# A change to a kernel

A Trainium2 kernel in raw Bass. Each change is traced through the code before it is run; then its result is given, and at the end why.

## The inputs

From the reference program:

~~~python
D_MODEL = 1024
BATCH = 1
SEQ = 256
DEPTH = 2
N_MIXERS = 2
N_A_LAYERS = (DEPTH + 1) // 2
N_B_LAYERS = DEPTH // 2
ATT_HEADS = 16
ATT_KV_HEADS = 4
HEAD_DIM = D_MODEL // ATT_HEADS
GROUP = ATT_HEADS // ATT_KV_HEADS
IDX_HEADS = 8
IDX_DIM = 64
TOPK_MAX = 256
Q_BLOCK = 128
ROPE_THETA = 10000.0
Q_COLS = ATT_HEADS * HEAD_DIM
KV_COLS = ATT_KV_HEADS * HEAD_DIM
IQ_COLS = IDX_HEADS * IDX_DIM
IK_COLS = IDX_DIM
IW_COLS = IDX_HEADS
IN_COLS = Q_COLS + 2 * KV_COLS + IQ_COLS + IK_COLS + IW_COLS
RWKV_HEAD = 64
RWKV_HEADS = D_MODEL // RWKV_HEAD
DECAY_LORA = 64
ICL_LORA = 64
GATE_LORA = 160
LNX_EPS = 64e-5
D_FF = 4 * D_MODEL
NORM_EPS = 1e-6
N_MIXERS_2 = 4
CONV_WIDTH = 3
CONV_DIM = D_MODEL
DIL_WINDOWS = (128, 512, 2048)
DIL_RATES = (1, 4, 16)
DIL_HEADS = 8
DIL_HEAD_DIM = D_MODEL // DIL_HEADS
DIL_DIM = DIL_HEADS * DIL_HEAD_DIM
SWA_HALF = 128
SWA_Q_HEADS = 16
SWA_KV_HEADS = 4
SWA_HEAD_DIM = 64
SWA_DIM = SWA_Q_HEADS * SWA_HEAD_DIM
DIFF_HEADS = 8
def setup_inputs(seed=0):
    out = dict(first_inputs(seed))
    for name, value in second_inputs(seed + 1).items():
        if name != "x":
            out[name + "_2"] = value
    return out
def setup_inputs(seed=0):
    import zlib
    import numpy as np
    out = dict(_drawn_inputs(seed))
    spreads = {}
    factors = {'rwkv_w1': 8.0,
     'rwkv_w2': 8.0,
     'rwkv_a0': 3.184,
     'rwkv_a1': 3.501,
     'rwkv_a2': 3.645,
     'rwkv_k_k': 4.519,
     'rwkv_k_a': 4.311,
     'rwkv_r_k': 3.441,
     'rwkv_lnx_w': 7.426,
     'rwkv_lnx_b': 7.47,
     'norm_g_2': 5.55,
     'final_g_2': 2.829}
    for name, (base, spread) in spreads.items():
        noise = np.random.default_rng([zlib.crc32(name.encode()), seed]).standard_normal(out[name].shape)
        drawn = base * np.exp(spread * noise) if base else spread * noise
        out[name] = __import__('jax').numpy.asarray(drawn.astype(out[name].dtype))
    for name, factor in factors.items():
        out[name] = (out[name] * factor).astype(out[name].dtype)
    return out
~~~

## The kernel

This version passes the check below. Parts that the changes do not touch are left out, as marked.

~~~python
from contextlib import ExitStack
import numpy as np
import concourse.bass as bass
from concourse import mybir
F32 = mybir.dt.float32
F32R = mybir.dt.float32r
BF16 = mybir.dt.bfloat16
ACT = mybir.ActivationFunctionType
ALU = mybir.AluOpType
AX = mybir.AxisListType
P = 128
SEQ = 256
TILES = SEQ // P
# ... lines 14 to 20 left out
BLOCK = 512
PER_BLOCK = 4
RING = 4
HEADS, KV_HEADS, HD = 16, 4, 64
GROUP = HEADS // KV_HEADS
IDX_HEADS = 8
TOPK = SEQ // 4
Q_COLS = HEADS * HD
KV_COLS = KV_HEADS * HD
IQ_COLS = IDX_HEADS * HD
# ... lines 31 to 34 left out
OFF_IW = OFF_IK + HD
IDX_SCALE = IDX_HEADS ** -0.5 * HD ** -0.5
# ... lines 37 to 49 left out
DIL_HEADS, DIL_HD, DIL_GROUPS = 8, 128, 3
DIL_RATES, DIL_HALF = (1, 4, 16), (64, 64, 64)
STREAM = {}
_at = 0
for _name, _blocks in (("dsa", 4), ("dsa_out", 2), ("mlp0", 16), ("rkv", 6), ("rwkv_out", 2), ("mlp1", 16),
                       ("conv", 8), ("conv_out", 2), ("dil", 16), ("dil_out", 2)):
    STREAM[_name] = _at
# ... lines 57 to 69 left out
def shape_constants():
    p = np.arange(P)
    t = np.arange(SEQ)
    ident = np.eye(P, dtype=np.float32)
# ... lines 74 to 84 left out
            head_of[h * RN:(h + 1) * RN, par, 2 * par + h] = 1.0
            for s in range(2):
                rows_of[:, s, par, h * RN:(h + 1) * RN] = (in_half == 32 * s + 2 * par + h)[:, None]
# ... lines 88 to 93 stand in the diff
        "own_mask": -(strict & block16).astype(np.float32),
        "cross_mask": -cross_mask.astype(np.float32),
        "key_mask": -strict.astype(np.float32),
# ... lines 97 to 111 left out
    parts_bf = {"ident_bf": ident, "causal": causal, "dil_mask": dil}
    return parts, parts_bf
def program(nc, A, out):
    parts, parts_bf = shape_constants()
    with ExitStack() as keep:
        def sem(name):
            return keep.enter_context(nc.semaphore(name))
# ... lines 119 to 121 left out
        bank = [keep.enter_context(nc.psum_tensor(f"bank{b}", [P, BLOCK], F32)) for b in range(8)]
# ... lines 123 to 142 left out
        const = sb("const", [P, n_const])
# ... lines 144 to 154 left out
        view, at = {}, 0
        for name, v in parts.items():
            n = int(np.prod(v.shape[1:]))
            view[name] = const[:, at:at + n]
            at += n
        at = 0
        for name, v in parts_bf.items():
            n = int(np.prod(v.shape[1:]))
            view[name] = const_bf[:, at:at + n]
            at += n
# ... lines 165 to 170 stand in the diff
        causal = view["causal"].rearrange("p (i s) -> p i s", i=TILES)
        dil_mask = view["dil_mask"].rearrange("p (i s) -> p i s", i=TILES)
        minus_unit, own_mask, key_mask, read_mask, head_ones = (view[n] for n in ("minus_unit", "own_mask", "key_mask", "read_mask", "head_ones"))
        cross_mask = view["cross_mask"].rearrange("p (m t) -> p m t", m=2)
        head_of = view["head_of"].rearrange("p (a h) -> p a h", a=2)
        rows_of = view["rows_of"].rearrange("p (s a m) -> p s a m", s=2, a=2)
# ... lines 177 to 191 left out
        def dsa_plan(t):
            return dict(
                qT=t("qT", [P, HEADS // 2, SEQ]), kT=t("kT", [P, KV_HEADS, SEQ]),
# ... lines 195 to 197 left out
                xs=t("xs", [P, 2, BLOCK]), rot=t("rot", [P, 2, BLOCK]),
# ... lines 199 to 203 left out
                w_idx=t("w_idx", [P, KT, 2 * HD + IDX_HEADS]),
# ... lines 205 to 236 left out
        def dil_plan(t):
            return dict(qk=t("qk", [P, 2 * DIL_GROUPS * DIL_HEADS, SEQ]), v=t("v_dil", [P, TILES, D]),
                        z=t("z_dil", [P, TILES, D]), xs=t("xs_d", [P, 2, BLOCK]), rot=t("rot_d", [P, 2, BLOCK]))
# ... lines 240 to 244 left out
        S = scope(dsa_plan)
# ... lines 246 to 272 left out
        diag_ready, sums_full, mid_total, mid_rooted = sem("diag_ready"), sem("sums_full"), sem("mid_total"), sem("mid_rooted")
        turned, f_ready = sem("turned"), sem("f_ready")
        act_hi_ready, act_lo_ready = sem("act_hi_ready"), sem("act_lo_ready")
# ... lines 276 to 281 stand in the diff
        p_scaled, p_scaled_act, first_full, first_hi, first_lo = (sem(n) for n in ("p_scaled", "p_scaled_act", "first_values", "first_values_hi", "first_values_lo"))
        pT_full, pT_ready, pT_ready_act, o_full, rden_ready, o_ready = (sem(n) for n in ("pT_full", "pT_ready", "pT_ready_act", "o_full", "rden_ready", "o_ready"))
        mod_loaded, mod_scaled, mod_used = ([sem(f"mod_{w}{n}") for n in range(3)] for w in ("loaded", "scaled", "used"))
# ... lines 285 to 331 left out
        def turned_units(u):
            return u + max(0, u - KV_HEADS)
        turned_before = turned_units(TILES * KV_HEADS)
        def values_full(u):
            return (first_full, turned)[u // KV_HEADS], u + 1
        def values_hi(u):
            return (first_hi, act_hi_ready)[u // KV_HEADS], u + 1
        def values_lo(u):
            return (first_lo, act_lo_ready)[u // KV_HEADS], u + 1
        def values_at(u):
            n = u % KV_HEADS
            return slice(None), slice(2 * n, 2 * n + 2), TOKENS[u // KV_HEADS]
# ... lines 344 to 420 left out
        def _(pool):
# ... lines 422 to 430 left out
            def modulation(l):
# ... lines 432 to 435 left out
                def take(n, k):
# ... lines 437 to 440 left out
                    else:
                        pool.tensor_tensor(total, total, part, ALU.add).then_inc(mod_used[n], 1)
# ... lines 443 to 466 left out
            def centre_values(half):
                at = slice(4 * half, 4 * half + 4)
                for h, rows in enumerate((slice(RN, P), slice(0, RN))):
                    v = R["uv"][rows, at, :, h, :].rearrange("p a c n -> p (a c) n")
                    mean = R["v_mean"][rows, at, :].rearrange("p a c -> p (a c)").unsqueeze(2).broadcast_to([RN, 4 * CHUNKS, RN])
                    pool.tensor_tensor(v, v, mean, ALU.add).then_inc(v_centred, 1)
# ... lines 473 to 495 left out
            def rwkv():
# ... lines 497 to 522 left out
                for b, u in ((0, 0), (2, 0), (1, 1), (3, 1)):
                    at = slice(2 * b, 2 * b + 2)
                    pool.wait_ge(bonus_taken, 2 * u + b // 2 + 1)
                    for pair in (2 * b, 2 * b + 1):
                        moved = pool.tensor_scalar(mixer["vT"][:, pair, :], mixer["vT"][:, pair, :], LNX_B[:, pair:pair + 1], None, ALU.add)
# ... lines 528 to 558 left out
        def _(act):
            def split_hi(base, k, it=None, turn=8):
# ... lines 561 to 565 left out
                act.activation(w_hi[:, slot, :], raw[:, slot, :], ACT.Copy).then_inc(hi_ready, 1)
# ... lines 567 to 581 left out
            def round_f(f, first=0, last=4):
                for b in range(first, last):
                    act.wait_ge(f_ready, 4 * f + b + 1)
                    act.activation(act_hi[0][:, 2 * b:2 * b + 2, :], act_f[:, 2 * b:2 * b + 2, :], ACT.Copy).then_inc(act_hi_ready, 1)
            def round_turned(n):
                for b in range(4):
                    act.wait_ge(turned, 4 * n + b + 1)
                    act.activation(act_hi[0][:, 2 * b:2 * b + 2, :].rearrange("p k t -> p (k t)"), bank[4 + b][:, :], ACT.Copy).then_inc(act_hi_ready, 1)
            def rope_move(r, k, src, xs, rot, n, half):
                if not isinstance(r, int) or r >= 2:
                    act.wait_ge(rope_done, r - 1)
                slot = k % 2
                act.activation(xs[:, slot, 0:n], src, ACT.Copy)
                for first in range(0, P, half):
                    to = first + half if (first // half) % 2 == 0 else first - half
                    mv = act.activation(rot[to:to + half, slot, 0:n], src[first:first + half, :], ACT.Copy)
                mv.then_inc(rope_x, 1)
            def init():
                act.dma_start(const[:, 0:P], A["const"][:, 0:P]).then_inc(ident_loaded, 16)
                act.dma_start(pcol[:, :], A["params"]).then_inc(params_loaded, 16)
                act.dma_start(S["w_idx"][:, :, :], A["w_idx"]).then_inc(idx_w_loaded, 16)
                for i in range(TILES):
                    square_row(i, x_loaded, 16 * TILES)
                early, early_bf = P + 2 * SEQ, P + TILES * SEQ
                act.dma_start(const[:, P:early], A["const"][:, P:early]).then_inc(const_loaded, 16)
                act.dma_start(const_bf[:, 0:early_bf], A["const_bf"][:, 0:early_bf]).then_inc(const_loaded, 16)
# ... lines 608 to 614 stand in the diff
                for l in range(2):
                    act.dma_start(gate[:, l, :], A["b_mod_2"][l, 2 * D:3 * D].partition_broadcast(P)).then_inc(gate_loaded, 16)
            def dsa():
# ... lines 618 to 623 stand in the diff
                for q in range(2, PER_BLOCK):
                    split_hi(base, q)
                act.wait_ge(idx_proj, 1)
                rope_bank(0, 4, SEQ)
                act.wait_ge(idx_proj, 2)
                act.activation(S["wi"][:, :, :], bank[5][:, 0:TILES * IDX_HEADS].rearrange("p (i h) -> p i h", i=TILES),
                               ACT.Copy, scale=IDX_SCALE).then_inc(wi_ready, 1)
                split_block(base, 4)
                act.wait_ge(granule_used, base + 4)
                rope_bank(1, 0)
                rope_bank(2, 1)
# ... lines 635 to 644 left out
                rope_bank(3, 2)
                act.activation(S["v"][:, :, :], bank[3][:, :].rearrange("p (i n) -> p i n", i=TILES), ACT.Copy).then_inc(v_ready, 1)
                for n in range(4, 8):
                    relu_scores(n)
                act.wait_ge(rope_done, 4)
                for n in range(KV_HEADS):
                    for half in range(2):
                        mv = act.activation(S["kT"][half * HD:(half + 1) * HD, n, :],
                                            S["k_rot"][(n % 2) * HD:(n % 2 + 1) * HD, n // 2, :], ACT.Copy)
                mv.then_inc(k_spread, 1)
                split_block(base, 12)
                act.wait_ge(granule_used, base + 12)
                rope_bank(4, 0)
# ... lines 658 to 664 stand in the diff
                    slot = u % 2
                    act.wait_ge(nb_ready, u + 1)
                    if u >= 2:
# ... lines 668 to 670 left out
                    w = seen(u // KV_HEADS)
                    for c in range(GROUP):
                        j, e = c // 2, c % 2
                        ex = act.activation(S["p"][:, slot, c, 0:w], bank[2 * slot + e][:, j * w:(j + 1) * w], ACT.Exp,
                                            bias=S["nb"][:, slot, 2 * e + j:2 * e + j + 1], scale=HD ** -0.5,
                                            accum_out=S["den"][:, slot, c:c + 1])
                    ex.then_inc(p_ready, 1)
                def weigh(u):
                    slot = u % 2
                    act.wait_ge(rden_ready, u + 1)
                    for c in range(2, GROUP):
                        p = S["p"][:, slot, c, 0:seen(u // KV_HEADS)]
                        weighed = act.activation(p, p, ACT.Copy, scale=S["rden"][:, slot, c:c + 1])
                    weighed.then_inc(p_scaled_act, 1)
                def round_values(u):
                    act.wait_ge(*values_full(u))
                    act.activation(act_hi[0][values_at(u)], bank[6 + u % 2][:, 0:SEQ].rearrange("p (j q) -> p j q", j=2), ACT.Copy).then_inc(values_hi(u)[0], 1)
                def copy_pT(u):
                    act.wait_ge(pT_full, turned_units(u + 1))
                    if u >= 2:
                        act.wait_ge(*values_full(u - 2))
# ... lines 692 to 699 stand in the diff
                    if u >= KV_HEADS:
                        copy_pT(u)
                    if u < PER_BLOCK:
                        split_hi(STREAM["dsa_out"], u)
                round_values(units - 1)
                split_block(STREAM["dsa_out"], 4)
            def mlp(l):
# ... lines 707 to 725 left out
                def round_mid(it, slot):
                    for b in range(2):
                        act.wait_ge(up_sq, it * 2 + (done + b + 1))
                        act.activation(M["hi"][:, slot, 2 * b:2 * b + 2, :], M["sq"][:, b, :].rearrange("p (k t) -> p k t", k=2), ACT.Copy).then_inc(mid_hi, 1)
                def scale_mod(k):
                    for n in range(3):
# ... lines 732 to 735 left out
                        act.activation(M["mod_w"][:, n, :], M["mod_w"][:, n, :], ACT.Copy,
# ... lines 737 to 760 left out
            def rwkv_in():
                base = STREAM["rkv"]
                def round_mix(j, parts=range(4)):
                    for b in parts:
                        act.wait_ge(mixed, 4 * TO_SPLIT[j] + b + 1)
                        act.activation(act_hi[j % 2][:, 2 * b:2 * b + 2, :], MIXED[TO_SPLIT[j]][:, 2 * b:2 * b + 2, :], ACT.Copy).then_inc(mix_hi, 1)
                def leave(n):
                    act.wait_ge(granule_used, base + PER_BLOCK * (n + 1))
                    c, half = n // 2, n % 2
                    for j in range(2):
                        src = bank[2 * half + j][:, :]
                        if c < 2:
                            at = 4 * half + 2 * j
                            dst, src = R["k" if c == 0 else "rr"][:, at:at + 2, :], src.rearrange("p (k t) -> p k t", k=2)
                            act.activation(dst, src, ACT.Copy).then_inc(rkv_copied, 1)
                        else:
                            for par in range(2):
                                of = src[par * CHUNK:(par + 1) * CHUNK, :].rearrange("p (a h v) -> p a h v", h=2, v=RN)
                                for h, rows in enumerate((slice(CHUNK, P), slice(0, CHUNK))):
                                    mv = act.activation(R["uv"][rows, 4 * half:4 * half + 4, 2 * j + par, h, :], of[:, :, h, :], ACT.Copy)
# ... lines 781 to 823 left out
                act.activation(R["mid"][LORA:P, :], bank[4][LORA:P, 0:SEQ], ACT.Copy).then_inc(mid_ready, 1)
# ... lines 825 to 847 left out
                for b in range(4):
                    act.wait_ge(glora_full, b + 1)
                    act.activation(glora[:, 2 * b:2 * b + 2, :], bank[b][:, :].rearrange("p (k t) -> p k t", k=2), ACT.Copy).then_inc(glora_ready, 1)
                decays(1)
            def decays(half):
# ... lines 853 to 859 left out
                act.activation(R["pc"][:, at, :], R["cum"][:, at, :].rearrange("p a (c t) -> p a c t", c=CHUNKS)[:, :, :, CHUNK - 1], ACT.Copy).then_inc(decay_ready, 1)
# ... lines 861 to 863 left out
            def rwkv_mid():
                for b in range(4):
                    act.wait_ge(vT_full, b + 1)
                    act.activation(mixer["vT"][:, 2 * b:2 * b + 2, :], bank[4 + b][:, :].rearrange("p (k t) -> p k t", k=2), ACT.Copy).then_inc(vT_ready, 1)
            def scan_loop():
# ... lines 869 to 874 left out
                for it in range(SCAN_TURNS):
# ... lines 876 to 880 left out
                    for u in range(2):
                        product(u, it, "square")
                        act.wait_ge(sc_dve[u], at_dve(it, "square_t"))
                        act.activation(scan[u]["n"][:, :, :], tiles(4 * u + 1), ACT.Copy).then_inc(sc_act[u], 1)
                    for u in range(2):
                        product(u, it, "fourth")
                        act.wait_ge(sc_dve[u], at_dve(it, "fourth_t"))
                        act.activation(scan[u]["n"][:, :, :], tiles(4 * u), ACT.Copy).then_inc(sc_act[u], 1)
                    for u in range(2):
                        product(u, it, "eighth")
                        act.activation(scan[u]["m"][:, :, :], tiles(4 * u), ACT.Copy).then_inc(sc_act[u], 1)
                    for u in range(2):
                        product(u, it, "kept")
                        act.activation(scan[u]["aw"][:, :, 0, :], tiles(4 * u + 2), ACT.Copy).then_inc(sc_act[u], 1)
                    for u in range(2):
                        product(u, it, "half")
                        act.activation(scan[u]["n"][:, :, :], tiles(4 * u), ACT.Copy).then_inc(sc_act[u], 1)
                    for u in range(2):
                        product(u, it, "taken")
                        act.activation(scan[u]["aw"][:, :, 1, :], tiles(4 * u + 3), ACT.Copy).then_inc(sc_act[u], 1)
                    for u in range(2):
                        product(u, it, "whole")
                        act.activation(scan[u]["n"][:, :, :], tiles(4 * u), ACT.Copy).then_inc(sc_act[u], 1)
# ... lines 904 to 907 left out
                    for u in range(2):
# ... lines 909 to 913 left out
                        act.activation(scan[u]["keys"][:, 0:4, :], pairs_of(4 * u + 2)[:, :, 0, :], ACT.Copy).then_inc(sc_act[u], 1)
                    for u in range(2):
# ... lines 916 to 922 left out
                        act.activation(R["y"][:, pair:pair + 2, :, :].rearrange("p a c t -> p (a c) t"), tiles(4 * u), ACT.Copy).then_inc(sc_act[u], 1)
            def rwkv_out():
# ... lines 925 to 932 left out
                def round_out(j):
                    at = (slice(None), FOURS[j % 2], TOKENS[j // 2])
                    act.wait_ge(mixed, 24 + j + 1)
                    act.activation(act_hi[0][at], act_f[at], ACT.Copy).then_inc(mix_hi, 1)
# ... lines 937 to 948 left out
            def conv():
# ... lines 950 to 973 left out
                for half in range(2):
# ... lines 975 to 993 left out
                    for j in range(2):
                        act.wait_ge(conv_y, 2 * half + j + 1)
                        dst = slice(4 * half + 2 * j, 4 * half + 2 * j + 2)
                        act.activation(act_hi[1][:, dst, :], two(C["y"], j), ACT.Copy).then_inc(act_hi_ready, 1)
                split_block(STREAM["conv_out"], 4)
            def dilated():
# ... lines 1000 to 1017 left out
                for n in range(4):
# ... lines 1019 to 1023 left out
                    for i in range(TILES):
                        dst = L["z" if n < 2 else "v"][:, i, n % 2 * BLOCK:(n % 2 + 1) * BLOCK]
                        act.activation(dst, bank[2 * (n % 2) + i][:, :], ACT.Silu if n < 2 else ACT.Copy).then_inc(vz_copied, 1)
                    if n == 1:
                        act.activation(warm[2], c_col[:, 0:1], ACT.Exp)
                units = DIL_HEADS * TILES
# ... lines 1030 to 1036 left out
                def copy_pT(u):
# ... lines 1038 to 1040 left out
                    act.activation(LA["pT"][:, u % 2, :, :], bank[4 + u % 2][:, 0:SEQ].rearrange("p (s t) -> p s t", s=TILES), ACT.Copy).then_inc(pT_ready_act, 1)
# ... lines 1042 to 1067 left out
        def _(dve):
            def split_lo(base, k, it=None, turn=8):
                g, slot = number(base, k, it, turn), (base + k) % RING
                dve.wait_ge(hi_ready, g + 1)
                dve.tensor_tensor(w_lo[:, slot, :], raw[:, slot, :], w_hi[:, slot, :].bitcast(F32), ALU.subtract).then_inc(lo_ready, 1)
# ... lines 1073 to 1075 left out
            def spread_rstd(n, i):
                dve.wait_ge(rstd_ready, TILES * n + i + 1)
                dve.tensor_scalar(diag[:, i, :], ident, rstd[:, i:i + 1], None, ALU.mult).then_inc(diag_ready, 1)
            def total_sum(i, count):
                dve.wait_ge(squared, count)
                dve.tensor_scalar(total[:, i:i + 1], sum1[:, i:i + 1], sum0[:, i:i + 1], EPS, ALU.add, ALU.add).then_inc(sums_full, 1)
            def mid_totals(i):
                dve.wait_ge(squared, (15, 17)[i])
                dve.tensor_scalar(mid_sum[:, i:i + 1], sum1[:, i:i + 1], sum0[:, i:i + 1], EPS, ALU.add, ALU.add).then_inc(mid_total, 1)
                dve.wait_ge(mid_total, i + 1)
                dve.tensor_scalar(mid_rest[:, i:i + 1], mid_sum[:, i:i + 1], EPS, gained0[:, i:i + 1], ALU.mult, ALU.add).then_inc(rstd_step, 1)
                dve.wait_ge(squared, (16, 18)[i])
                dve.wait_ge(rstd_step, i + 1)
                dve.tensor_tensor(total[:, i:i + 1], gained1[:, i:i + 1], mid_rest[:, i:i + 1], ALU.add).then_inc(sums_full, 1)
# ... lines 1090 to 1122 left out
            def rope_sum(r, k, dst, xs, rot, table, n):
                slot, groups = k % 2, n // SEQ
                def tab(a):
                    return table[:, a:a + 1, :].broadcast_to([P, groups, SEQ])
                def grp(t):
                    return t[:, slot, 0:n].rearrange("p (g t) -> p g t", g=groups)
                dve.wait_ge(rope_x, r + 1)
                dve.tensor_tensor(dst, grp(xs), tab(0), ALU.mult)
                dve.tensor_tensor(grp(rot), grp(rot), tab(1), ALU.mult).then_inc(rope_step, 1)
                dve.wait_ge(rope_step, r + 1)
                dve.tensor_tensor(dst, dst, grp(rot), ALU.add).then_inc(rope_done, 1)
# ... lines 1134 to 1136 left out
            def add_tile(name, n, i, l=None, tmp=None):
# ... lines 1138 to 1150 left out
                dve.tensor_tensor(to, to, src, ALU.add).then_inc(x_updated, 1)
# ... lines 1152 to 1159 left out
            def dsa():
                base = STREAM["dsa"]
                def rope(r, dst, n=BLOCK):
                    rope_sum(r, r, dst, S["xs"], S["rot"], rope64, n)
                dve.wait_ge(ident_loaded, 16)
                for i in range(TILES):
                    dve.wait_ge(squared, i + 1)
                    dve.tensor_scalar(total[:, i:i + 1], sum1[:, i:i + 1], EPS, None, ALU.add).then_inc(sums_full, 1)
# ... lines 1168 to 1176 left out
                dve.tensor_scalar(less_k_a[:, :], K_A, -1.0, 1.0, ALU.mult, ALU.add).then_inc(less_ready, 1)
                rope(0, S["ki_rot"][:, :].unsqueeze(1), SEQ)
                split_block(base, 4)
                rope(1, S["qiT"][:, 0:2, :])
                rope(2, S["qiT"][:, 2:4, :])
                split_block(base, 8)
                rope(3, S["k_rot"][:, :, :])
                dve.wait_ge(wi_ready, 1)
                score = [S["score"][:, i, 0:seen(i)] for i in range(TILES)]
                for m in range(TILES * IDX_HEADS):
# ... lines 1187 to 1193 left out
                    dve.scalar_tensor_tensor(score[i], relu, S["wi"][:, i, head:head + 1], score[i] if h else causal[:, i, 0:seen(i)],
                                             ALU.mult, ALU.add).then_inc(scored, 1)
                step = 0
                dve.wait_ge(scored, 16)
                for turn in range(TOPK // 8):
# ... lines 1199 to 1207 left out
                    if turn % 2:
                        split_lo(base, 12 + turn // 2)
                for i in range(TILES):
# ... lines 1211 to 1213 left out
                    dve.tensor_tensor(S["bias"][:, i, 0:seen(i)], score[i], causal[:, i, 0:seen(i)], ALU.add).then_inc(selected, 1)
                for r in range(2):
                    rope(4 + r, S["qT"][:, 2 * r:2 * r + 2, :])
                units = TILES * KV_HEADS
                def maxima(u):
                    slot = u % 2
                    dve.wait_ge(s_full, u + 1)
                    if u >= 2:
                        dve.wait_ge(p_ready, u - 1)
                    for j in range(2):
                        mx = dve.tensor_reduce(S["mx"][:, slot, 2 * j:2 * j + 2], bank[2 * slot + j][:, 0:2 * seen(u // KV_HEADS)]
                                               .rearrange("p (e t) -> p e t", e=2), AX.X, ALU.max)
                    mx.then_inc(max_ready, 1)
                    dve.wait_ge(max_ready, u + 1)
                    dve.tensor_scalar(S["nb"][:, slot, :], S["mx"][:, slot, :], -HD ** -0.5, None, ALU.mult).then_inc(nb_ready, 1)
                def weigh(u):
                    slot = u % 2
                    dve.wait_ge(p_ready, u + 1)
                    if u >= 2:
                        dve.wait_ge(p_scaled_act, u - 1)
                    dve.reciprocal(S["rden"][:, slot, :], S["den"][:, slot, :]).then_inc(rden_ready, 1)
                    dve.wait_ge(rden_ready, u + 1)
                    w = seen(u // KV_HEADS)
                    p = S["p"][:, slot, 0:2, 0:w]
                    dve.tensor_tensor(p, p, S["rden"][:, slot, 0:2].unsqueeze(2).broadcast_to([P, 2, w]), ALU.mult).then_inc(p_scaled, 1)
# ... lines 1239 to 1242 left out
                    dve.tensor_copy(S["pT"][:, u % 2, 0, :], bank[4][:, :]).then_inc(pT_ready, 1)
                def rest_values(u):
                    dve.wait_ge(*values_hi(u))
# ... lines 1246 to 1263 stand in the diff
            def mlp(l, following):
                base, done = STREAM[f"mlp{l}"], 2 * FF_STEPS * l
# ... lines 1266 to 1274 left out
                def step(it):
                    split_block(base, 4, it)
                    split_lo(base, 8, it)
                    rest_mid(it, 0)
                    for q in range(1, PER_BLOCK):
                        split_lo(base, 8 + q, it)
# ... lines 1281 to 1284 left out
                split_lo(base, 4 + 8 * last)
                rest_mid(last, 1)
                for q in range(1, PER_BLOCK):
                    split_lo(base, 4 + 8 * last + q)
                dve.wait_ge(squared, 4 + 6 * l)
                dve.tensor_scalar(square_sum, sum1, EPS, None, ALU.add).then_inc(square_step, 1)
# ... lines 1291 to 1293 left out
                def add_down(i, n):
                    to = X[:, i, HALVES[n]]
                    dve.scalar_tensor_tensor(to, bank[2 + 2 * i + n][:, :], square_rstd[:, i:i + 1], to, ALU.mult, ALU.add).then_inc(x_updated, 1)
# ... lines 1297 to 1322 left out
                split_lo(STREAM[following], 0)
            def modulation(l):
                dve.wait_ge(mod_full, 4 * l + 2)
                dve.tensor_tensor(mod_col[:, l, :], bank[1][:, 0:2 * KT], B_MOD[l], ALU.add).then_inc(mod_ready, 1)
            def mod_gain(l):
                dve.wait_ge(mod_ready, 4 * l + 1)
                dve.scalar_tensor_tensor(gain[:, l, :], mod_col[:, l, KT:2 * KT], 1.0, NORM2[l], ALU.add, ALU.mult).then_inc(mod_ready, 1)
            def gate_rows(l, banks=(5, 3)):
                dve.wait_ge(gate_loaded, 32)
                for n, b in enumerate(banks):
                    dve.wait_ge(mod_full, 4 * l + 3 + n)
                    to = gate[:, l, n * BLOCK:(n + 1) * BLOCK]
                    dve.tensor_tensor(to, to, bank[b][:, :], ALU.add).then_inc(mod_ready, 1)
            halves = (slice(0, RN), slice(RN, P))
            def rwkv_in():
# ... lines 1338 to 1398 left out
                dve.tensor_tensor(R["raw_kk"], R["k"][:, :, :], K_K.unsqueeze(2).broadcast_to([P, PAIRS, SEQ]), ALU.mult).then_inc(kk_made, 1)
# ... lines 1400 to 1428 left out
            def means(half):
                dve.wait_ge(rkv_copied, 10 + 2 * half)
                at = slice(4 * half, 4 * half + 4)
                for h, rows in enumerate((slice(RN, P), slice(0, RN))):
                    dve.tensor_reduce(R["v_mean"][rows, at, :].rearrange("p a c -> p (a c)"),
                                      R["uv"][rows, at, :, h, :].rearrange("p a c n -> p (a c) n"), AX.X, ALU.add).then_inc(v_step, 1)
# ... lines 1435 to 1452 left out
            def scan_loop():
# ... lines 1454 to 1459 left out
                for it in range(SCAN_TURNS):
# ... lines 1461 to 1464 left out
                    def grow(u, name):
                        product(u, name)
                        q = scan[u]["q"][:, :, :]
                        dve.tensor_tensor(q, q, tiles(4 * u + 1), ALU.add).then_inc(sc_dve[u], 1)
                    for u in range(2):
# ... lines 1470 to 1477 left out
                        dve.tensor_tensor(q, n, all_tiles(unit), ALU.add).then_inc(sc_dve[u], 1)
# ... lines 1479 to 1526 left out
                    for u in range(2):
# ... lines 1528 to 1533 left out
                        dve.tensor_tensor(r, r, bank[4 * u + 1][:, 0:6 * CHUNK].rearrange("p (a t) -> p a t", a=2), ALU.add).then_inc(sc_dve[u], 1)
                        product(u, "flow")
                        dve.tensor_tensor(R["kk"][:, at, CHUNK:3 * CHUNK].rearrange("p a (c t) -> p a c t", c=2),
                                          bank[4 * u + 2][:, 0:4 * CHUNK].rearrange("p (a c t) -> p a c t", a=2, c=2),
                                          unit.unsqueeze(1).unsqueeze(1).broadcast_to([P, 2, 2, RN]), ALU.add).then_inc(sc_dve[u], 1)
                        dve.tensor_tensor(R["g"][:, at, 0:3, :], bank[4 * u + 3][:, 0:6 * CHUNK].rearrange("p (a c t) -> p a c t", a=2, c=3),
                                          R["pc"][:, at, 0:3].unsqueeze(3).broadcast_to([P, 2, 3, RN]), ALU.mult).then_inc(sc_dve[u], 1)
            def rwkv_out():
# ... lines 1542 to 1544 left out
                def add_y(c):
                    dve.wait_ge(y_full, c)
                    dve.tensor_tensor(Y[:, :, c, :], Y[:, :, c, :], rows(2 + c % 2), ALU.add).then_inc(y_ready, 1)
# ... lines 1548 to 1552 left out
                for c in range(1, CHUNKS - 1):
                    dve.wait_ge(chain_full, c)
                    st = state[:, c - 1, :, :]
                    dve.tensor_tensor(st, rows(c - 1), R["pc"][:, :, c:c + 1].broadcast_to([P, PAIRS, RN]), ALU.mult).then_inc(chain_scaled, 1)
                    dve.wait_ge(chain_scaled, c)
                    dve.tensor_tensor(st, st, G[:, :, c, :], ALU.add).then_inc(chain_ready, 1)
                    add_y(c)
                def variance(half):
                    at = TOKENS[half]
                    dve.wait_ge(var_full, half + 1)
                    dve.tensor_scalar(per_head[:, at], bank[6 + half][:, at], 1.0 / RN, LNX_EPS, ALU.mult, ALU.add).then_inc(sums_ready, 1)
# ... lines 1564 to 1568 left out
                def offset_out(j):
                    at = (slice(None), FOURS[j % 2], TOKENS[j // 2])
                    dve.wait_ge(out_step, j + 1)
                    dve.tensor_tensor(act_f[at], act_f[at], mixer["vT"][at], ALU.add).then_inc(mixed, 1)
# ... lines 1573 to 1664 left out
            def dilated():
# ... lines 1666 to 1677 left out
                units = DIL_HEADS * TILES
                def maxima(u):
                    slot = u % 2
                    dve.wait_ge(s_full, 8 + u + 1)
                    if u >= 2:
                        dve.wait_ge(p_ready, 8 + u - 1)
                    dve.tensor_reduce(LA["mx"][:, slot:slot + 1], bank[u % 4][:, :], AX.X, ALU.max).then_inc(max_ready, 1)
                    dve.wait_ge(max_ready, 8 + u + 1)
                    dve.tensor_scalar(LA["nb"][:, slot:slot + 1], LA["mx"][:, slot:slot + 1], -DIL_HD ** -0.5, None, ALU.mult).then_inc(nb_ready, 1)
                def join(u):
# ... lines 1688 to 1691 left out
                    dve.tensor_tensor(own, own, LA["p"][:, slot, SEQ:SEQ + P], ALU.add).then_inc(probs_sum, 1)
                    dve.reciprocal(LA["rden"][:, slot:slot + 1], LA["den"][:, slot:slot + 1])
                    dve.wait_ge(probs_sum, 2 * u + 1)
                    dve.tensor_tensor(own, own, LA["p"][:, slot, SEQ + P:SEQ + 2 * P], ALU.add).then_inc(probs_sum, 1)
# ... lines 1696 to 1734 left out
        def _(pe):
# ... lines 1736 to 1832 left out
            def dsa():
# ... lines 1834 to 1843 left out
                for kt in range(KT):
                    mm = pe.matmul(bank[4][:, 0:SEQ], S["w_idx"][:, kt, 0:2 * HD], act_f[:, kt, :], start=kt == 0, stop=kt == KT - 1)
                mm.then_inc(idx_proj, 1)
                for i in range(TILES):
                    for kt in range(KT):
                        mm = pe.matmul(bank[5][:, i * IDX_HEADS:(i + 1) * IDX_HEADS], act_f[:, kt, i * P:(i + 1) * P],
                                       S["w_idx"][:, kt, 2 * HD:], start=kt == 0, stop=kt == KT - 1)
# ... lines 1851 to 1869 left out
                pe.wait_ge(rope_done, 3)
                for step in range(4):
# ... lines 1872 to 1874 left out
                    for j in range(2):
                        for e in range(2):
                            rows = slice(e * HD, (e + 1) * HD)
# ... lines 1878 to 1883 left out
                units = TILES * KV_HEADS
                def logits(u):
                    i, n, slot = u // KV_HEADS, u % KV_HEADS, u % 2
                    if u >= 2:
                        pe.wait_ge(p_ready, u - 1)
                    w = seen(i)
                    if i == 0:
                        pe.wait_ge(rope_done, 5 + n)
                    for e in range(2):
                        dst = bank[2 * slot + e][:, 0:2 * w].rearrange("p (j s) -> p j s", j=2)
                        pe.matmul(dst, ident_bf, S["bias"][:, i:i + 1, 0:w].broadcast_to([P, 2, w]), start=True, stop=False, skip_group_check=True)
                    for j in range(2):
                        for e in range(2):
                            rows = slice(e * HD, (e + 1) * HD)
                            mm = pe.matmul(bank[2 * slot + e][:, j * w:(j + 1) * w], S["qT"][rows, 2 * n + j, i * P:(i + 1) * P],
                                           S["kT"][rows, n, 0:w], start=False, stop=True, skip_group_check=True)
                    mm.then_inc(s_full, 1)
                def turn_probs(u):
# ... lines 1902 to 1905 left out
                    if u > KV_HEADS:
                        pe.wait_ge(pT_ready_act, u - KV_HEADS)
                    for s in range(u // KV_HEADS + 1):
                        for c in range(GROUP):
                            mm = pe.transpose(bank[4 + s][:, c * P:(c + 1) * P], S["p"][:, u % 2, c, s * P:(s + 1) * P], ident)
                        mm.then_inc(pT_full, 1)
# ... lines 1912 to 1919 stand in the diff
                        pe.wait_ge(*values_lo(u - 2))
                    for s in range(u // KV_HEADS + 1):
                        heads = S["pT"][:, slot, s, :].rearrange("p (j e q) -> p j e q", j=2, e=2)
                        for e in range(2):
                            mm = pe.matmul(bank[6 + slot][e * HD:(e + 1) * HD, 0:SEQ], S["v"][:, s, n * HD:(n + 1) * HD], heads[:, :, e, :],
                                           start=s == 0, stop=s == u // KV_HEADS)
                    mm.then_inc(values_full(u)[0], 1)
                pe.wait_ge(rope_x, 6)
                pe.wait_ge(v_ready, 1)
                pe.wait_ge(k_spread, 1)
# ... lines 1930 to 1937 stand in the diff
                    turn_probs(u)
                values(units - 1)
                out_linear("dsa_out", 1, following=0)
# ... lines 1941 to 2312 left out
            def dilated():
# ... lines 2314 to 2317 left out
                with pe.Fori(0, 6) as it:
                    for n in range(2):
                        pe.wait_ge(rope_x, it * 4 + (6 + 2 * n))
# ... lines 2321 to 2325 left out
                for n in range(4):
                    if n < 2:
                        pe.wait_ge(rope_x, 30 + 2 * n)
# ... lines 2329 to 2331 left out
                units = DIL_HEADS * TILES
                def logits(u):
                    h, i, scores = u // TILES, u % TILES, bank[u % 4]
                    if u >= 4:
                        pe.wait_ge(p_ready, 8 + u - 3)
                    pe.matmul(scores[:, :], ident_bf, dil_mask[:, i, :], start=True, stop=False, skip_group_check=True)
                    for g, keys, first in dil_keys(i):
                        q, n = g * DIL_HEADS + h, keys.stop - keys.start
                        mm = pe.matmul(scores[:, first:first + n], L["qk"][:, q, i * P:(i + 1) * P],
                                       L["qk"][:, DIL_GROUPS * DIL_HEADS + q, keys], start=False, stop=True, skip_group_check=True)
                    mm.then_inc(s_full, 1)
                def turn_probs(u):
                    pe.wait_ge(probs_sum, 2 * u + 2)
                    if u >= 2:
                        pe.wait_ge(pT_ready_act, KV_HEADS + u - 1)
# ... lines 2347 to 2349 left out
                def values(u):
                    h, slot = u // TILES, u % 2
                    pe.wait_ge(pT_ready_act, KV_HEADS + u + 1)
# ... lines 2353 to 2358 left out
                pe.wait_ge(rope_done, 32)
# ... lines 2360 to 2369 left out
                pe.wait_ge(o_ready, units)
# ... lines 2371 to 2406 left out
~~~

## The check

Each version is built for the chip and then run in the instruction-level simulator with its race detector on. The run must end, and the outputs must be finite and agree with the reference within bounds. A version can fail by a data race, a semaphore race, a deadlock, NaN or inf, wrong values, a read of memory that it has not written, or a refusal by the build. The simulator fills memory that was never written with NaN and refuses most reads of bytes that still belong to an earlier tile.

## Change 1, to the kernel above

~~~diff
--- before.py
+++ after.py
@@ -88,6 +88,7 @@
     parts = {
         "ident": ident,
         "rope64": rope_rows(HD, P),
+        "swap": ident[p // HD * HD + (p + HD // 2) % HD],
         "rope128": rope_rows(DIL_HD, P)[:, :, dil_order()],
         "unit": (row == col).astype(np.float32),
         "minus_unit": -(row == col).astype(np.float32),
@@ -165,6 +166,7 @@
         sum0, sum1, total, rstd, mid_sum, mid_rest, gained0, gained1, mid_rstd, square_sum, square_rstd = (stat[:, 2 * n:2 * n + 2] for n in range(11))
         warm = [stat[:, 22:23], stat[:, 23:24], stat[:, 24:25]]
         diag = per_head[:, :].rearrange("p (i t) -> p i t", i=TILES)
+        swap = view["swap"]
         ident, ident_bf, ones, unit = view["ident"], view["ident_bf"], view["ones"], view["unit"]
         rope64 = view["rope64"].rearrange("p (a t) -> p a t", a=2)
         rope128 = view["rope128"].rearrange("p (a t) -> p a t", a=2)
@@ -276,6 +278,7 @@
         x_updated, x_step = sem("x_updated"), sem("x_step")
         idx_proj = sem("idx_proj")
         rope_x, rope_step, rope_done = sem("rope_x"), sem("rope_step"), sem("rope_done")
+        rope_turned = sem("rope_turned")
         k_spread, v_ready, wi_ready = sem("k_spread"), sem("v_ready"), sem("wi_ready")
         idx_full, idx_relu, scored, top_step, selected = (sem(n) for n in ("idx_full", "idx_relu", "scored", "top_step", "selected"))
         s_full, max_ready, nb_ready, p_ready = sem("s_full"), sem("max_ready"), sem("nb_ready"), sem("p_ready")
@@ -608,7 +611,7 @@
                 act.wait_ge(params_loaded, 16)
                 act.activation(c_col[:, :], COND, ACT.Silu).then_inc(cond_ready, 1)
             def late_loads():
-                early, early_bf = P + 2 * SEQ, P + TILES * SEQ
+                early, early_bf = 2 * P + 2 * SEQ, P + TILES * SEQ
                 act.dma_start(const[:, early:n_const], A["const"][:, early:n_const]).then_inc(const_rest_loaded, 16)
                 act.dma_start(const_bf[:, early_bf:n_const_bf], A["const_bf"][:, early_bf:n_const_bf]).then_inc(const_rest_loaded, 16)
                 act.dma_start(scale_row[:, :], A["final_norm"].partition_broadcast(P)).then_inc(scale_loaded, 16)
@@ -618,6 +621,9 @@
                 base = STREAM["dsa"]
                 def rope_bank(r, b, n=BLOCK):
                     rope_move(r, r, bank[b][:, 0:n], S["xs"], S["rot"], n, HD // 2)
+                def rope_copy(r, b):
+                    act.wait_ge(rope_done, r - 1)
+                    act.activation(S["xs"][:, r % 2, :], bank[b][:, :], ACT.Copy).then_inc(rope_x, 1)
                 for q in range(2):
                     split_hi(base, q)
                 round_f(0)
@@ -658,7 +664,8 @@
                 rope_bank(5, 1)
                 act.activation(warm[0], c_col[:, 0:1], ACT.Exp)
                 act.wait_ge(granule_used, base + 16)
-                rope_bank(6, 6)
+                rope_copy(6, 6)
+                rope_copy(7, 7)
                 late_loads()
                 units = TILES * KV_HEADS
                 def exps(u):
@@ -692,8 +699,6 @@
                     act.activation(S["pT"][:, u % 2, 1, :], bank[5][:, :], ACT.Copy).then_inc(pT_ready_act, 1)
                 for u in range(units):
                     exps(u)
-                    if u == 0:
-                        rope_bank(7, 7)
                     weigh(u)
                     if u >= 1:
                         round_values(u - 1)
@@ -1246,18 +1251,31 @@
                     at = values_at(u)
                     dve.tensor_tensor(act_lo[0][at], bank[6 + u % 2][:, 0:SEQ].rearrange("p (j q) -> p j q", j=2),
                                       act_hi[0][at].bitcast(F32), ALU.subtract).then_inc(values_lo(u)[0], 1)
+                def turned_rope(r, dst):
+                    xs, rot = S["xs"][:, r % 2, :], S["rot"][:, r % 2, :]
+                    def pairs(t):
+                        return t.rearrange("p (g t) -> p g t", g=2)
+                    def tab(a):
+                        return rope64[:, a:a + 1, :].broadcast_to([P, 2, SEQ])
+                    dve.wait_ge(rope_x, r + 1)
+                    dve.tensor_tensor(dst, pairs(xs), tab(0), ALU.mult)
+                    dve.wait_ge(rope_turned, r - 5)
+                    dve.tensor_tensor(pairs(rot), pairs(bank[r][:, :]), tab(1), ALU.mult).then_inc(rope_step, 1)
+                    dve.wait_ge(rope_step, r + 1)
+                    dve.tensor_tensor(dst, dst, pairs(rot), ALU.add).then_inc(rope_done, 1)
                 maxima(0)
+                maxima(1)
                 for u in range(units):
+                    weigh(u)
+                    if u and u + 1 < units:
+                        maxima(u + 1)
                     if u < 2:
-                        rope(6 + u, S["qT"][:, 4 + 2 * u:6 + 2 * u, :])
-                    weigh(u)
-                    if u + 1 < units:
-                        maxima(u + 1)
+                        turned_rope(6 + u, S["qT"][:, 4 + 2 * u:6 + 2 * u, :])
                     if u >= 1:
                         rest_values(u - 1)
                     copy_pT(u)
-                    if u < PER_BLOCK:
-                        split_lo(STREAM["dsa_out"], u)
+                    if u >= KV_HEADS:
+                        split_lo(STREAM["dsa_out"], u - KV_HEADS)
                 rest_values(units - 1)
                 split_block(STREAM["dsa_out"], 4)
                 take_out("dsa_out", "mlp0")
@@ -1912,8 +1930,8 @@
                 def values(u):
                     n, slot = u % KV_HEADS, u % 2
                     pe.wait_ge(pT_ready, u + 1)
-                    if u == 0:
-                        pe.wait_ge(rope_x, 8)
+                    if u < 2:
+                        pe.wait_ge(rope_done, 7 + u)
                     if u >= KV_HEADS:
                         pe.wait_ge(pT_ready_act, u + 1 - KV_HEADS)
                     if u >= 2:
@@ -1930,8 +1948,12 @@
                 pe.wait_ge(const_loaded, 32)
                 pe.wait_ge(selected, TILES)
                 logits(0)
+                logits(1)
+                for r in range(6, 8):
+                    pe.wait_ge(rope_x, r + 1)
+                    pe.matmul(bank[r][:, :], swap, S["xs"][:, r % 2, :], start=True, stop=True).then_inc(rope_turned, 1)
                 for u in range(units):
-                    if u + 1 < units:
+                    if u and u + 1 < units:
                         logits(u + 1)
                     if u >= 1:
                         values(u - 1)
~~~

### Trace

1. The hunks in order.
   - `parts` gains `"swap"`, [128, 128], between `rope64` and `rope128`. Every later offset in `const` moves by 128.
   - `swap = view["swap"]` is a new name.
   - `rope_turned` is a new semaphore.
   - `late_loads` has `early` changed from `P + 2 * SEQ` to `2 * P + 2 * SEQ`.
   - ACT gains `rope_copy`, which writes `xs` only and increments `rope_x`.
   - ACT issues `rope_copy(6, 6)` and `rope_copy(7, 7)` before the unit loop; the `rope_bank(7, 7)` inside it is removed.
   - DVE gains `turned_rope`; `maxima(1)` is hoisted, and `split_lo` moves to u = 4..7.
   - PE `values` waits on `rope_done` for u < 2 instead of `rope_x` at u = 0.
   - PE hoists `logits(1)` and runs two swap matmuls into banks 6 and 7.

2. The contents of `swap`. Row p is `ident[p // 64 * 64 + (p + 32) % 64]`. Row 0 has its one at column 32, row 32 at column 0, row 64 at column 96 and row 127 at column 95. The matrix is symmetric, so `swap.T @ xs` puts partition p's partner at p. The old `rope_move` with half = 32 copies src 0..31 to rot 32..63 and src 32..63 to rot 0..31, which is the same exchange. The signs stay in table row 1. The permutation is right.

3. Where do `swap`'s bytes lie, and who writes them? The view loop assigns columns in dictionary order. `ident` takes 0:128. `rope64` is viewed as `"p (a t)"` with a = 2 and t = 256, so it takes 128:640. `swap` takes 640:768, and `rope128` starts at 768.

4. The loads of `const` in the printed code are three.
   - In `init`: `act.dma_start(const[:, 0:P], A["const"][:, 0:P])` covers 0:128.
   - In `init`: `early, early_bf = P + 2 * SEQ, P + TILES * SEQ`, followed by `act.dma_start(const[:, P:early], ...)`. Here early = 128 + 512 = 640, so 128:640 is covered.
   - In `late_loads`: the new early is 256 + 512 = 768, and `const[:, early:n_const]` covers 768 to the end.

   Does the diff raise the `early` in `init` as well? The hunk at old line 608 starts with `act.wait_ge(params_loaded, 16)`, the line after `init`'s `const_bf` load. Counting down from line 582, `init`'s `early` line is old line 605, outside every hunk. Each function has its own local `early`, so the change in `late_loads` does not reach `init`. Columns 640:768 fall between the two loads. Before the change both values were 640 and the loads met without a gap.

5. Could another line write those columns? The lines around the `const` allocation and some of other engines' code are left out. The printed loads partition the array by these `early` values, and no printed line touches 640:768. Nothing printed supplies the bytes of `swap`.

6. The first reader is PE: `pe.matmul(bank[r][:, :], swap, S["xs"][:, r % 2, :], start=True, stop=True)` for r = 6. It takes all 128 × 128 of `swap` as stationary. Its waits are `const_loaded` 32, which covers 128:640 and the `const_bf` part, and `rope_x` 7. Neither concerns 640:768, and no load of those columns exists to be waited for. The read therefore meets never-written bytes on every schedule. If it were allowed to run, the NaN would enter bank 6, `rot` and the last four rows of `qT`, and then the logits.

7. Is PE certain to arrive there? `logits(0)` needs `rope_done` 5 and `logits(1)` needs 6; DVE issues `rope(4)` and `rope(5)` before `maxima(0)`. ACT runs `rope_bank(5, 1)`, waits for `granule_used`, then `rope_copy(6, 6)` with `rope_done` ≥ 5 and `rope_copy(7, 7)` with `rope_done` ≥ 6. None of these depends on the swap matmul. `rope_x` reaches 7, and the matmul is reached.

8. Does the new order deadlock before that or later?
   - DVE: `maxima(0)` and `maxima(1)` need `s_full` 1 and 2, given by the hoisted logits. `weigh(0)` needs `p_ready` 1, from ACT's `exps(0)`, which needs `nb_ready` 1.
   - At u = 0 DVE runs `turned_rope(6)` with `rope_turned` ≥ 1, making `rope_done` 7. PE at u = 1 runs `logits(2)`, which needs exactly 7.
   - At u = 1 DVE's `maxima(2)` needs `s_full` 3, available, and then `turned_rope(7)` makes `rope_done` 8. PE at u = 2 needs 8 for `logits(3)`.
   - At u = 7 the `u + 1 < units` guard stops both engines.

   The chain advances without a cycle.

9. Banks 6 and 7. `rope_copy` reads bank 6, then its `rope_x` increment releases the matmul that overwrites it. `turned_rope(6)` reads bank 6 and ends in `rope_done` 7, and `values(0)` waits for `rope_done` 7 before writing that bank. `values(1)` waits for 8 and writes bank 7. Since the PSUM page of the Trainium skill asks for a guard per bank, these semaphores supply it.

10. `xs` slots. `rope_copy(6)` writes slot 0 after `rope_done` 5, when rope 4 has finished; `rope_copy(7)` writes slot 1 after 6. `rot` slot 0 is last read by rope 4's final add, and `turned_rope(6)` writes it from DVE after that add has completed, since PE's `rope_turned` follows `rope_x` 7, which follows `rope_done` 5. In slot 1, rope 7 follows `rope_done` 6 in the same way.

11. `split_lo` at u = 4..7 uses granules 0..3 of `dsa_out`. ACT issues the matching `split_hi` at u = 0..3, so `hi_ready` is met earlier than needed. Operand legality: `swap` and `xs` are both fp32 in SBUF, the output is 512 fp32 in one bank, and the `tensor_tensor` in `turned_rope` has one PSUM input. All are allowed.

12. Weighing. The synchronisation and the arithmetic hold on the printed lines. One fault is certain on every schedule: columns 640:768 of `const` are loaded by nobody, because `init` stops at 640 and `late_loads` starts at 768. The first swap matmul reads them. The forecast is a failure by a read of unwritten memory, with NaN in the results as the other way it could show.

Verdict before the run: it reads memory that it has not written, or goes out of bounds (chance of passing: 3 in 100).

### Result

The version read memory that it had not written, or went out of bounds.

~~~text
RuntimeError: Attempt to read data for sbuf tensor const (id: 19) accessed memory that's uninitialized
~~~

## Trying a fix

Steps 3 to 6 found this fault. The message's `const` is the tensor holding `swap` at columns 640:768; `init` loads `P:early` only to 640, and `late_loads` starts at 768. Raising `init`'s `early` also puts the columns under `const_loaded`, which PE already awaits before the swap matmul.

~~~diff
--- before.py
+++ after.py
@@ -606,5 +606,5 @@
                 for i in range(TILES):
                     square_row(i, x_loaded, 16 * TILES)
-                early, early_bf = P + 2 * SEQ, P + TILES * SEQ
+                early, early_bf = 2 * P + 2 * SEQ, P + TILES * SEQ
                 act.dma_start(const[:, P:early], A["const"][:, P:early]).then_inc(const_loaded, 16)
                 act.dma_start(const_bf[:, 0:early_bf], A["const_bf"][:, 0:early_bf]).then_inc(const_loaded, 16)
~~~

`init` now loads 128:768 and `late_loads` continues at 768, so every column has one writer. The number of DMAs is unchanged and `const_loaded` still reaches 32, before which PE does not read `swap`. No tensor grows. The remaining risk is a fault that the stopped run hid: bank 6 or 7 reuse, the moved `split_lo` against left-out waits, or a semaphore race in the hoisted maxima. The printed waits order these, so a pass is likely. Chance of passing: 88 in 100.

The patched version passed the check.

The run confirms that joining the two loads at column 768 cures the fault, with the swap matmuls and the new order of logits and rope kept; the patched version was not run on a chip. It adds no wait and gives up no part of the change. The printed code shows no second place to mend. The hunks passed together, and none was tested alone.

## Why change 1 failed

The rule, that a read needs an earlier write, comes from the check and the message. In the original kernel both `early` values were 640, so the loads met. On a chip the matmul would multiply by whatever SBUF held, so by the code banks 6 and 7 would hold garbage that `turned_rope` carries into `qT`: harm, not run.

The trace in hindsight. The forecast was right. Step 4 decided it, by comparing the two local `early` values and placing `init`'s line outside the hunks; the repair, which edits that line, bears it out. Steps 3 and 6 supplied the place of `swap` and its likely first reader; the message confirms the tensor but not the reader. Step 5 rested on left-out lines, and the run agrees with its conclusion. The patched version keeps the new order of logits, rope and values, so its pass fits steps 8 to 11 in the simulator; it settles nothing about the chip.

To carry over. When a constant is inserted into a packed array that is loaded in parts, recompute its columns and check that the partial loads still cover every column that is read, and that each reader waits for the load that holds its columns. Look closely where two functions each compute the split under the same local name.
